# A change to a kernel

A Trainium2 kernel in raw Bass. Each change is traced through the code before it is run; then its result is given, and at the end why.

## The inputs

From the reference program:

~~~python
D_MODEL = 1024
BATCH = 1
SEQ = 256
DEPTH = 2
GRID_W = 64
CTX_LEN = 256
N_MIXERS = 3
MOD_CHUNKS = 6
NORM_EPS = 1e-6
SGU_CHUNK = 128
SGU_WIDTH = 2 * D_MODEL
SGU_GROUPS = 8
SGU_GROUP_DIM = SGU_WIDTH // SGU_GROUPS
POOL_WINDOWS = (2, 4, 8, 16)
POOL_WIDTH = D_MODEL
POOL_GROUPS = len(POOL_WINDOWS)
POOL_GROUP_DIM = POOL_WIDTH // POOL_GROUPS
HEAD_DIM = 128
N_Q_HEADS = D_MODEL // HEAD_DIM
N_KV_HEADS = 2
Q_PER_KV = N_Q_HEADS // N_KV_HEADS
AXIS_DIM = HEAD_DIM // 2
ROPE_THETA = 10000.0
ATTN_BLOCK = 128
PEER_HEADS = 8
PEER_KEYS = 128
PEER_EXPERTS = PEER_KEYS * PEER_KEYS
PEER_TOPK = 16
PEER_QDIM = 256
PEER_HALF = PEER_QDIM // 2
PEER_CHUNK = 128
kernel_name = 'hybrid_diffusion_sgu_pool_gqa_peer'
_drawn_inputs = setup_inputs
def setup_inputs(seed: int = 0) -> dict:
    key = jax.random.key(seed)
    ks = iter(jax.random.split(key, 32))
    def nrm(shape, scale):
        return jax.random.normal(next(ks), shape, jnp.float32) * scale
    d = D_MODEL
    n_sgu = len(range(0, DEPTH, N_MIXERS))
    n_pool = len(range(1, DEPTH, N_MIXERS))
    n_attn = len(range(2, DEPTH, N_MIXERS))
    qkv_w = (N_Q_HEADS + 2 * N_KV_HEADS) * HEAD_DIM
    return {
        'x': nrm((BATCH, SEQ, d), 1.0),
        'c': nrm((BATCH, d), 1.0),
        'ctx': nrm((BATCH, CTX_LEN, d), 1.0),
        'c_ctx': nrm((d,), 1.0),
        'ada_w': nrm((DEPTH, d, MOD_CHUNKS * d), 0.5 * d ** -0.5),
        'ada_b': nrm((DEPTH, MOD_CHUNKS * d), 0.02),
        'norm1_g': 1.0 + nrm((DEPTH, d), 0.05),
        'norm2_g': 1.0 + nrm((DEPTH, d), 0.05),
        'sgu_w_in': nrm((n_sgu, d, 2 * SGU_WIDTH), d ** -0.5),
        'sgu_v_gain': 1.0 + nrm((n_sgu, SGU_WIDTH), 0.05),
        'sgu_w_s': nrm((n_sgu, SGU_GROUPS, SGU_CHUNK, SGU_CHUNK), SGU_CHUNK ** -0.5),
        'sgu_b_s': 1.0 + nrm((n_sgu, SGU_GROUPS, SGU_CHUNK), 0.05),
        'sgu_w_out': nrm((n_sgu, SGU_WIDTH, d), SGU_WIDTH ** -0.5),
        'pool_w_in': nrm((n_pool, d, POOL_WIDTH), d ** -0.5),
        'pool_w_grp': nrm((n_pool, POOL_GROUPS, POOL_GROUP_DIM, POOL_GROUP_DIM), POOL_GROUP_DIM ** -0.5),
        'pool_scale': 1.0 + nrm((n_pool, POOL_WIDTH), 0.05),
        'pool_w_out': nrm((n_pool, POOL_WIDTH, d), POOL_WIDTH ** -0.5),
        'attn_w_qkv': nrm((n_attn, d, qkv_w), d ** -0.5),
        'attn_q_gain': 1.0 + nrm((n_attn, HEAD_DIM), 0.05),
        'attn_k_gain': 1.0 + nrm((n_attn, HEAD_DIM), 0.05),
        'attn_w_o': nrm((n_attn, N_Q_HEADS * HEAD_DIM, d), (N_Q_HEADS * HEAD_DIM) ** -0.5),
        'peer_w_q': nrm((DEPTH, d, PEER_HEADS * PEER_QDIM), d ** -0.5),
        'peer_k1': nrm((DEPTH, PEER_HEADS, PEER_KEYS, PEER_HALF), PEER_HALF ** -0.5),
        'peer_k2': nrm((DEPTH, PEER_HEADS, PEER_KEYS, PEER_HALF), PEER_HALF ** -0.5),
        'peer_u': nrm((DEPTH, PEER_EXPERTS, d), d ** -0.5),
        'peer_v': nrm((DEPTH, PEER_EXPERTS, d), PEER_HEADS ** -0.5),
        'final_gain': 1.0 + nrm((d,), 0.05),
    }
def setup_inputs(seed=0):
    import zlib
    import numpy as np
    out = dict(_drawn_inputs(seed))
    spreads = {}
    factors = {'norm2_g': 2.966, 'sgu_v_gain': 4.01, 'sgu_b_s': 4.168, 'pool_scale': 4.04}
    for name, (base, spread) in spreads.items():
        noise = np.random.default_rng([zlib.crc32(name.encode()), seed]).standard_normal(out[name].shape)
        drawn = base * np.exp(spread * noise) if base else spread * noise
        out[name] = __import__('jax').numpy.asarray(drawn.astype(out[name].dtype))
    for name, factor in factors.items():
        out[name] = (out[name] * factor).astype(out[name].dtype)
    return out
~~~

## The kernel

This version passes the check below. Parts that the changes do not touch are left out, as marked.

~~~python
from contextlib import ExitStack
import concourse.bass as bass
import numpy as np
from concourse import mybir
P = 128
D = 1024
KT = D // P
T = 256
TT = T // P
LAYERS = 2
CHUNKS = 6
EPS = 1e-6
SGU_W = 2048
SGU_FT = SGU_W // P
SGU_G = 8
HEADS = 8
KEYS = 128
# ... lines 18 to 22 left out
RAW = 4
# ... lines 24 to 30 left out
STREAM = [("w_v", 0, 16), ("w_u", 0, 16), ("w_out", 0, 16), ("w_q", 0, 16), ("u", 0, EXP_TILES), ("v", 0, EXP_TILES),
          ("p_in", 1, 8), ("p_out", 1, 8), ("w_q", 1, 16), ("u", 1, EXP_TILES), ("v", 1, EXP_TILES)]
BASE = {}
TOTAL = 0
for _name, _layer, _tiles in STREAM:
    BASE[_name, _layer] = TOTAL
    TOTAL += _tiles
def build(nc, xt_d, c_d, ada_d, adab_d, n1_d, n2_d, fg_d, w_in_d, vg_d, ws_d, bs_d, w_out_d, p_in_d, p_grp_d,
          ps_d, p_out_d, w_q_d, k1_d, k2_d, u_d, v_d, out_d):
# ... lines 40 to 43 left out
    stream_dram = {("w_v", 0): w_in_d[SGU_FT:2 * SGU_FT], ("w_u", 0): w_in_d[0:SGU_FT], ("w_out", 0): w_out_d,
                   ("p_in", 1): p_in_d, ("p_out", 1): p_out_d}
    for layer in range(LAYERS):
        stream_dram["w_q", layer] = w_q_d[layer]
        stream_dram["u", layer] = u_d[layer]
        stream_dram["v", layer] = v_d[layer]
    ctx = ExitStack()
    with ctx:
        def sb(name, shape, dt=fp32, at=None):
            return (at or ctx).enter_context(nc.sbuf_tensor(name, shape, dt))
        def sem(name):
            return ctx.enter_context(nc.semaphore(name))
# ... lines 56 to 82 left out
        mod = sb("mod", [P, LAYERS * CHUNKS * KT])
        adab = sb("adab", [P, LAYERS * CHUNKS * KT])
        n1 = sb("n1", [P, LAYERS * KT])
        n2 = sb("n2", [P, LAYERS * KT])
# ... lines 87 to 100 left out
        cond = sb("cond", [P, D])
        selG = sb("selG", [P, T, 2, 2], fp16)
        with ExitStack() as mix:
            UV = sb("UV", [P, 32, T], at=mix)
            gH = sb("gH", [P, SGU_FT, T], f32r, at=mix)
            gL = sb("gL", [P, SGU_FT, T], f32r, at=mix)
            vtok = sb("vtok", [P, TT, SGU_W], at=mix)
            sq = sb("sq", [P, KT, T], at=mix)
            hf = sb("hf", [P, KT, T], at=mix)
            bs = sb("bs", [P, SGU_G, P], at=mix)
            ws = sb("ws", [P, SGU_G, P], at=mix)
            keys = sb("keys", [P, 2, HEADS, KEYS], at=mix)
            Z = sb("Z", [P, KT, PAD + T + PAD], at=mix)
        with ExitStack() as sp_:
            sb("under_spare", [P, 72 * T], at=sp_)
            spare = sb("spare", [P, KT * P], at=sp_)
        with ExitStack() as ad:
            ada_f = [sb(f"ada_f{x}", [P, D], at=ad) for x in range(16)]
        front_raw = []
        for under, count in ((64, 4), (88, 2), (100, 3)):
            with ExitStack() as fr:
# ... lines 122 to 129 stand in the diff
        with ExitStack() as ad:
            ada_v = [sb(f"ada_v{x}", [P, D], at=ad) for x in range(4)]
        with ExitStack() as tk:
            sb("under_topk", [P, 80 * T], at=tk)
            S = sb("S", [P, TT, 2 * HEADS, KEYS], at=tk)
            top_v = sb("top_v", [P, TT, 2 * HEADS, TOPK], at=tk)
            top_i = sb("top_i", [P, TT, 2 * HEADS, TOPK], u32, at=tk)
            top_f = sb("top_f", [P, TT, 2 * HEADS, TOPK], bf16, at=tk)
            best = sb("best", [P, TT, HEADS, TOPK], at=tk)
            C = sb("C", [P, HEADS, TOPK * TOPK], at=tk)
            M = sb("M", [P, HK // 2, TOPK], bf16, at=tk)
# ... lines 141 to 147 left out
        with ExitStack() as oo:
            sb("under_otok", [P, 88 * T], at=oo)
            otok = sb("otok", [P, TT, D], at=oo)
        ring = [ctx.enter_context(nc.psum_tensor(f"ring{b}", [P, 512], fp32)) for b in range(BANKS)]
        O = [ctx.enter_context(nc.psum_tensor(f"O{b}", [P, 512], fp32)) for b in range(2)]
        O23 = ctx.enter_context(nc.psum_tensor("O23", [P, D], fp32))
        O += [O23[:, 0:HALF], O23[:, HALF:]]
        s_first = sem("s_first")
        s_bias = sem("s_bias")
        s_x = sem("s_x")
        s_keys = sem("s_keys")
        s_small = sem("s_small")
# ... lines 160 to 165 stand in the diff
        s_sum = sem("s_sum")
        s_query = sem("s_query")
        s_query_sum = sem("s_query_sum")
        s_acc = sem("s_acc")
        s_row = sem("s_row")
        s_cond = sem("s_cond")
        s_filled = sem("s_filled")
        s_shift = sem("s_shift")
        s_raw = [sem(f"s_raw{x}") for x in range(RAW)]
        s_h = sem("s_h")
        s_l0 = sem("s_l0")
# ... lines 177 to 235 left out
        def modcol(layer, chunk, j=0, n=KT):
            at = (layer * CHUNKS + chunk) * KT + j
            return mod[:, at:at + n]
        wsn = sq[:, :, :].rearrange("p a b -> p (a b)").rearrange("p (c n) -> p c n", c=TT)
        MIX_AT = {3: (0, 1), 4: (2, 3), 5: (4, 5), 6: (6, 7), 8: (8, 9), 11: (10, 11), 13: (12, 13), 14: (14, 15)}
        HIGH_AT = {8: (0, 1), 9: (2, 3), 10: (4, 5), 11: (6, 7), 12: (8,), 13: (9, 10), 14: (11,), 15: (12, 13)}
        LOW_AT = {9: (0, 1), 10: (2, 3), 11: (4, 5), 12: (6, 7), 13: (8,), 14: (9, 10), 15: (11,)}
        bias_loads = [(adab[:, :], adab_d), (n1[:, :], n1_d)]
        small_loads = [(n2[:, :], n2_d), (fg[:, :], fg_d), (vg[:, :], vg_d), (ps[:, :], ps_d), (bs[:, :, :], bs_d),
                       (ws[:, :, :], ws_d)]
        BIAS, SMALL = 16 * len(bias_loads), 16 * len(small_loads)
# ... lines 247 to 252 stand in the diff
        BLOCK_GROUPS = 3
        FRONT_RAW = range(3, 12)
        def raw_count(t):
            skipped = sum(x % RAW == t % RAW for x in FRONT_RAW)
            return 16 * (t // RAW + 1) - (16 * skipped if t >= FRONT_RAW.stop else 0)
        BLOCK_TILES = 4 * BLOCK_GROUPS
        V_LO, V_HI = BAND, 124
        W_V, W_U, W_OUT = BASE["w_v", 0], BASE["w_u", 0], BASE["w_out", 0]
        ACT_EVACS = 32
        QUERY_NARROW, QUERY_WIDE = 3, 13
        ACT_PER_LAYER = QUERY_NARROW + EXP_TILES
# ... lines 264 to 271 left out
        for n, us in enumerate(STEP_US):
            clock += us
            while tile < BAND - 4 and FIRST_SUM_US + (tile - NARROW) * TILE_US <= clock:
                SUMS_AFTER.setdefault(n, []).append(tile)
                clock, tile = clock + SUM_US, tile + 1
        SUMS_REST = range(tile, BAND)
        GATE_UNIT = 2.0 ** 14
        HALVES = (0, BASE["p_in", 1] - BASE["u", 0])
        BY_POOL = (BASE["u", 0], BASE["u", 1] - SEARCH)
        WHOLE = (BASE["u", 0] + SEARCH, BASE["u", 1] + SEARCH - (BASE["p_in", 1] - BASE["u", 0] - SEARCH))
        @block.sync
        def _(sp):
            def load(src, base, i, s, first=False):
                if not first:
# ... lines 286 to 294 stand in the diff
            def load_gate(t):
                if t in FRONT_RAW:
                    sp.dma_start(front_raw[t - 3][:, :], stream_dram["w_v", 0][t]).then_inc(s_fraw[t - 3], 16)
                else:
                    if t >= RAW:
                        sp.wait_ge(s_pe, t - RAW + 1)
                    sp.dma_start(raw[t % RAW][:, :], stream_dram["w_v", 0][t]).then_inc(s_raw[t % RAW], 16)
            def load_ada_v(x, k):
                sp.wait_ge(s_acc, KT * x + (ADA_V0 + k - 3))
                sp.dma_start(ada_v[k % 4][:, :], ada_d[ds(KT * x + (ADA_V0 + k), 1)]).then_inc(s_ada[k % 4], 16)
            sp.dma_start(csT[:, :], c_d).then_inc(s_first, 16)
            sp.dma_start(XT[:, :, :], xt_d).then_inc(s_x, 16)
            for g in range(4):
                if g == 0:
                    load_gate(0)
                load_front(4 * g)
                load_front(4 * g + 1)
                load_gate(3 * g + (g == 0))
                load_front(4 * g + 2)
                load_front(4 * g + 3)
# ... lines 315 to 340 stand in the diff
                done = 0
                if name == "w_q":
# ... lines 343 to 348 stand in the diff
                    sp.wait_ge(s_raw[0], raw_count(base))
                    sp.dma_start(spare[:, :], src[4]).then_inc(s_raw[0], 16)
                    for s in range(1, 4):
                        load(src, base, 1, s)
                    done = 8
                if name == "u":
                    with sp.Fori(0, BAND // 4) as i:
                        for s in range(4):
                            load(src, base, i, s)
                    for k in range(KT):
                        for s in range(4):
                            load(src, base, BAND // 4 + k, s)
                        if k == 0:
                            sp.wait_ge(s_sel, layer + 1)
                        load_ada(ada_u, ADA_U[layer] + k)
                    done = BAND + 4 * KT
                if (name, layer) == ("v", 0):
                    with sp.Fori(0, V_LO // 4) as i:
                        for s in range(4):
                            load(src, base, i, s)
                    with sp.Fori(0, (V_HI - V_LO) // 12) as x:
                        for s in range(12):
                            load(src, base, 3 * x + V_LO // 4, s)
# ... lines 372 to 374 left out
                with sp.Fori(done // 4, tiles // 4) as i:
                    for s in range(4):
                        load(src, base, i, s)
            for p in range(4):
                sp.wait_ge(s_hf, p + 1)
                sp.dma_start(out_d[:, 2 * p:2 * p + 2, :], hf[:, 2 * p:2 * p + 2, :]).then_inc(s_out, 16)
            sp.wait_ge(s_out, 64)
        @block.gpsimd
        def _(pool):
            pool.memset(ident[:, :], 0.0).then_inc(s_const, 1)
            pool.memset(mean_w[:, :], 1.0 / D).then_inc(s_const, 1)
# ... lines 386 to 391 left out
            def low_second(base, i, s, n=1, place=None):
                pool.wait_ge(s_h, 4 * i + (base + s + 1))
                nc.gpsimd.tensor_tensor(wL[s % RAW][:, HALF:], (place or raw[s % RAW])[:, HALF:],
                                        wH[s % RAW][:, HALF:].bitcast(fp32), ALU.subtract).then_inc(s_l1, n)
            def low_early(s, n=1):
                pool.wait_ge(s_h, W_OUT + s + 1)
                for at in range(0, D, 2 * P):
# ... lines 399 to 404 left out
            def front_low(t):
                pool.wait_ge(s_h, t + 1)
                for at in (0, HALF):
                    src = front_raw[t - 3] if t in FRONT_RAW else raw[t % RAW]
                    nc.gpsimd.tensor_tensor(wL[t % RAW][:, at:at + HALF], src[:, at:at + HALF],
# ... lines 410 to 414 left out
            for layer in range(LAYERS):
                base, end = (0, BASE["p_in", 1])[layer], BASE["u", layer]
# ... lines 417 to 430 left out
                for t in range(16):
                    low_second(BASE["w_q", layer], 0, t, place=spare if t == 4 else None)
# ... lines 433 to 435 left out
                if layer == 0:
                    pool.wait_ge(s_h, BASE["p_in", 1] + 3)
                    pool.wait_ge(s_acc, ADA_U1)
                    pool.dma_start(UV[:, 0:8, :], p_grp_d).then_inc(s_late, 16)
                    pool.wait_ge(s_pe, BASE["v", 0] + 116)
                    pool.dma_start(keys[:, 0], k1_d[1]).then_inc(s_late, 16)
                    pool.dma_start(keys[:, 1], k2_d[1]).then_inc(s_late, 16)
        @block.scalar
        def _(act):
            def split_high(base, i, s, place=None):
                act.wait_ge(s_raw[s % RAW], 16 * i + raw_count(base + s))
                nc.scalar.activation(wH[s % RAW][:, :], (place or raw[s % RAW])[:, :], ACT.Copy).then_inc(s_h, 1)
            def ahead(base, i, s):
                split_high(base, i, s + 3)
# ... lines 450 to 466 left out
            def gated_high(f, count):
                act.wait_ge(s_gf, count)
# ... lines 469 to 473 left out
            for dst, src in bias_loads:
                act.dma_start(dst, src).then_inc(s_bias, 16)
# ... lines 476 to 487 left out
            def front_h(k):
                act.wait_ge(s_acc, 2 * k + 1)
                nc.scalar.activation(gs[:, 0, k:k + 1], modcol(0, 1, k, 1), ACT.Identity, scale=n1[:, k:k + 1],
                                     bias=adab[:, KT + k:KT + k + 1]).then_inc(s_gain, 1)
                act.wait_ge(s_acc, 2 * k + 2)
# ... lines 493 to 496 left out
            def front_high(t):
                if t in FRONT_RAW:
# ... lines 499 to 501 left out
                    nc.scalar.activation(wH[t % RAW][:, :], front_raw[t - 3][:, :], ACT.Copy).then_inc(s_h, 1)
# ... lines 503 to 514 left out
            for layer in range(LAYERS):
                if layer == 0:
# ... lines 517 to 534 left out
                    for g in range(3):
                        tokens_squared(g)
                        split_high(W_U, 0, g)
                    tokens_out(3)
                    for t in range(16):
                        ahead(W_U, t // 4, t % 4)
# ... lines 541 to 545 left out
                        act.wait_ge(s_pe, W_U + t + 1)
# ... lines 547 to 550 left out
                    ahead(W_OUT, 0, 0)
                    gated_high(15, 16)
                    act.wait_ge(s_small, SMALL)
# ... lines 554 to 556 left out
                    for j in range(KT):
                        for kk in range(2):
                            if 0 < 2 * j + kk < 15:
                                ahead(W_OUT, j // 2, 2 * (j % 2) + kk)
# ... lines 561 to 567 left out
                else:
                    base = BASE["p_in", 1]
# ... lines 570 to 607 left out
                    for j in range(KT):
                        if 1 < j < KT - 1:
                            ahead(base, j // 4, j % 4)
# ... lines 611 to 613 left out
                        if j == 1:
                            ahead(base, 0, 1)
# ... lines 616 to 618 left out
                for t in range(16):
# ... lines 620 to 622 left out
                    else:
                        ahead(BASE["w_q", layer], t // 4, t % 4)
# ... lines 625 to 629 left out
                def experts(lo, hi):
                    with act.Fori(lo // 4, hi // 4) as i:
                        for s in range(4):
                            ahead(BASE["u", layer], i, s)
# ... lines 634 to 639 left out
                def search_experts(lo, hi, first=False):
                    with act.Fori(lo // 4, hi // 4) as i:
                        for s in range(4):
                            if not first or s == 3:
                                act.wait_ge(s_sum, 4 * i + (wide_before(layer, s) - 2))
                            ahead(BASE["u", layer], i, s)
                            if not first or s == 3:
# ... lines 647 to 653 left out
                search_experts(NARROW, NARROW + 4, first=True)
                search_experts(NARROW + 4, 40)
                for t in range(40, 44):
                    ahead(BASE["u", layer], t // 4, t % 4)
# ... lines 658 to 671 left out
                def wide_experts(lo, hi):
                    with act.Fori(lo // 4, hi // 4) as i:
                        for s in range(4):
                            act.wait_ge(s_sum, 4 * i + wide_before(layer, BAND + s))
                            ahead(BASE["u", layer] + BAND, i, s)
# ... lines 677 to 684 left out
                act.wait_ge(s_acc, ADA_U[layer] + KT)
                wide_experts(104 - BAND, BAND - 4)
                def split_gated(i, s, first=False):
                    if not first:
# ... lines 689 to 692 left out
                for s in range(4):
                    if s == 3:
                        act.wait_ge(s_gated, NGRP * (2 * layer + 1))
                        split_gated(0, 0, first=True)
                        split_gated(0, 1, first=True)
                    act.wait_ge(s_sum, wide_before(layer, BAND + 4 * last + s))
                    gelu(last, s - 1)
                    ahead(BASE["u", layer] + BAND, last, s)
# ... lines 701 to 708 left out
                split_gated(0, 2, first=True)
# ... lines 710 to 718 left out
                    split_gated(last, s + 3)
                with act.Fori(last + 1, 31) as i:
                    for s in range(4):
                        ahead_gated(i, s)
                warm_root()
                ahead_gated(31, 0)
                if layer < LAYERS - 1:
                    for s in (1, 2):
                        ahead(base, 31, s)
                act.wait_ge(s_half, layer + 1)
                for tt in range(TT):
# ... lines 730 to 740 stand in the diff
            steps = [0]
            def step(ins):
                steps[0] += 1
                ins.then_inc(s_vstep, 1)
                return steps[0]
            def after(n):
                dve.wait_ge(s_vstep, n)
            def low_first(base, i, s, n=1, place=None):
                width = D if base < W_OUT and base + 4 * i + s < W_OUT else HALF
                dve.wait_ge(s_h, 4 * i + (base + s + 1))
                nc.vector.tensor_tensor(wL[s % RAW][:, 0:width], (place or raw[s % RAW])[:, 0:width],
                                        wH[s % RAW][:, 0:width].bitcast(fp32), ALU.subtract).then_inc(s_l0, n)
# ... lines 753 to 760 left out
            def ahead(base, i, s):
                low_first(base, i, s + 2)
            def ahead_whole(base, i, s):
                low_tile(base, i, s + 2)
            def add_ada(tile, at):
                nc.vector.scalar_tensor_tensor(tile[:, :], tile[:, :], 1.0, cond[:, :], ALU.mult, ALU.mult,
                                               accum_out=mod[:, at:at + 1]).then_inc(s_acc, 1)
            def add_ada_psum(tile, at):
                both = O23[:, :]
                nc.vector.scalar_tensor_tensor(tile[:, :], tile[:, :], 1.0, both, ALU.mult, ALU.mult,
                                               accum_out=mod[:, at:at + 1]).then_inc(s_acc, 1)
# ... lines 772 to 780 stand in the diff
                last = step(nc.vector.tensor_tensor(mod[:, lo:hi], mod[:, lo:hi], adab[:, lo:hi], ALU.add))
                after(last)
                if unit is not None:
                    last = step(nc.vector.tensor_scalar(mod[:, lo:hi], mod[:, lo:hi], unit, None, ALU.mult))
                for m in norms:
                    gain = (n1, n2)[m % 2]
                    last = step(nc.vector.scalar_tensor_tensor(gs[:, m, :], modcol(m // 2, 3 * (m % 2) + 1), 1.0,
                                                               gain[:, m // 2 * KT:m // 2 * KT + KT], ALU.add, ALU.mult))
                after(last)
            def inverse_root(n):
# ... lines 791 to 795 left out
            def low_h(n, k):
                dve.wait_ge(s_hH, KT * n + k + 1)
                nc.vector.scalar_tensor_tensor(hL[:, k, :], sq[:, k, :], modcol(n // 2, 3 * (n % 2), k, 1),
                                               hH[:, k, :].bitcast(fp32), ALU.add, ALU.subtract).then_inc(s_hin, 1)
            def norm(n):
# ... lines 801 to 804 left out
                        ins = nc.vector.scalar_tensor_tensor(hf[:, k, :], XT[:, k, :], fg[:, k:k + 1], O[2][:, 0:T], ALU.mult,
                                                             ALU.mult)
                        if k % 2:
                            ins.then_inc(s_hf, 1)
                    return
                scaled(n, 0)
                scaled(n, 1)
                for k in range(KT):
                    low_h(n, k)
                    if k + 2 < KT:
# ... lines 815 to 820 stand in the diff
            dve.wait_ge(s_const, 5)
            nc.vector.tensor_copy(iota_b[:, :], iota[:, :])
            def window(x):
                return vtok[:, 1, x * T:x * T + T]
            def window_ready(g):
                def ends(row):
                    return row.rearrange("p (b e) -> p b e", e=PAD)[:, 0:T // PAD:T // PAD - 1, :]
                place, hi_t, lo_t = window(0), ends(window(1)), ends(window(2))
                if g == PG - 1:
                    step(nc.vector.tensor_scalar(place[:, 0:P], iota_b[:, :], 0.0, None, ALU.add))
                    after(step(nc.vector.tensor_scalar(place[:, P:T], iota_b[:, :], float(P), None, ALU.add)))
# ... lines 832 to 834 left out
                step(nc.vector.tensor_scalar(hi_t, ends(place), half, float(T), ALU.add, ALU.min))
                after(step(nc.vector.tensor_scalar(lo_t, ends(place), -half, 0.0, ALU.add, ALU.max)))
                after(step(nc.vector.tensor_tensor(hi_t, hi_t, lo_t, ALU.subtract)))
                step(nc.vector.reciprocal(ends(window(3 + g)), hi_t))
            nc.vector.memset(tick[:, 1:2], 0.0).then_inc(s_bank_v, 4)
            nc.vector.memset(tick[:, 2:3], 0.0).then_inc(s_bank_a, 4)
            dve.wait_ge(s_bias, BIAS)
            nc.vector.scalar_tensor_tensor(adab[:, KT:2 * KT], adab[:, KT:2 * KT], 1.0, n1[:, 0:KT], ALU.add, ALU.mult)\
                .then_inc(s_unit, 1)
            dve.wait_ge(s_cond, 2)
            def rooted(k):
                return step(nc.vector.tensor_tensor(sq[:, k, :], XT[:, k, :], O[1][:, 0:T], ALU.mult))
            for k in range(KT):
# ... lines 848 to 860 stand in the diff
                    dve.wait_ge(s_rstd, 1)
                if k < 2:
                    last = rooted(k)
                after(last)
                dve.wait_ge(s_gain, 2 * k + 1)
                nc.vector.tensor_scalar(sq[:, k, :], sq[:, k, :], gs[:, 0, k:k + 1], None, ALU.mult).then_inc(s_xn, 1)
            low_h(0, KT - 1)
# ... lines 868 to 874 stand in the diff
            for layer in range(LAYERS):
                if layer == 0:
                    def gate_tile(f):
                        dve.wait_ge(s_mixed, f + 1)
                        g = f // (SGU_FT // SGU_G)
                        nc.vector.scalar_tensor_tensor(
                            hf[:, f % 8, :].rearrange("p (c t) -> p c t", c=TT),
                            O[f % 4][:, 0:T].rearrange("p (c t) -> p c t", c=TT), vg[:, f:f + 1],
                            bs[:, g:g + 1, :].to_broadcast([P, TT, P]), ALU.mult, ALU.add).then_inc(s_sv, 1)
                    def gate_by(f):
                        dve.wait_ge(s_sv, f + 1)
                        dve.wait_ge(s_bank_a, 4 + SGU_FT + f + 1)
                        nc.vector.tensor_tensor(UV[:, SGU_FT + f, :], hf[:, f % 8, :], UV[:, f, :], ALU.mult)\
                            .then_inc(s_gf, 1)
                    def gated_low(f):
                        dve.wait_ge(s_gH, f + 1)
                        nc.vector.tensor_tensor(gL[:, f, :], UV[:, SGU_FT + f, :], gH[:, f, :].bitcast(fp32),
                                                ALU.subtract).then_inc(s_gL, 1)
# ... lines 893 to 900 stand in the diff
                            nc.vector.tensor_reduce(ssum[:, :], ssq[:, :].rearrange("p (c f) -> p c f", c=TT), AX.X,
                                                    ALU.add).then_inc(s_ssq, 1)
                        if t == 1:
                            dve.wait_ge(s_small, SMALL)
                            dve.wait_ge(s_vstd, 1)
                            after(step(nc.vector.reciprocal(ssum[:, :], vstd[:, :])))
                            for c in range(TT):
                                nc.vector.tensor_scalar(wsn[:, c, :], ws[:, :, :].rearrange("p g t -> p (g t)"),
                                                        ssum[:, c:c + 1], None, ALU.mult).then_inc(s_vn, 1)
                        if t == 10:
# ... lines 911 to 918 left out
                            gated_low(f)
                    gate_by(14)
                    gated_low(12)
                    gate_by(15)
                    gated_low(13)
                    gated_low(14)
                    gated_low(15)
                    dve.wait_ge(s_filled, 2)
                    for j in range(KT):
                        for s in range(2):
# ... lines 929 to 935 stand in the diff
                        dve.wait_ge(s_pe, W_OUT + 4 * (j // 2) + 3 + j % 2)
                        residual(0, 2, j, ring[j % 4]).then_inc(s_bank_v, 1)
                else:
                    base = BASE["p_in", 1]
                    W = PAD + T + PAD
                    step(nc.vector.memset(Z[:, :, 0:PAD], 0.0))
                    after(step(nc.vector.memset(Z[:, :, PAD + T:], 0.0)))
                    lev = [hf[:, :, :].rearrange("p a b -> p (a b)")[:, a * 2 * W:(a + 1) * 2 * W]
                           .rearrange("p (c w) -> p c w", c=2) for a in range(2)]
                    def pooled_low(n):
# ... lines 946 to 966 left out
                    def low_both(t):
                        i, s = t // 4, t % 4
                        low_first(base, i, s)
# ... lines 970 to 973 left out
                    low_first(base, 0, 3)
# ... lines 975 to 990 left out
                    for j in range(KT):
                        if j < KT - 2:
                            low_both(KT + j + 2)
                        else:
                            low_first(base, 4, j - KT + 2)
# ... lines 996 to 1018 left out
                for t in range(16):
                    if t == 2:
                        low_first(BASE["w_q", layer], 0, 4, place=spare)
                    elif 0 < t < 14:
                        ahead(BASE["w_q", layer], t // 4, t % 4)
# ... lines 1024 to 1029 left out
                def topk_step(n):
# ... lines 1031 to 1034 left out
                    elif n < 39:
# ... lines 1036 to 1045 left out
                    elif n == 39:
# ... lines 1047 to 1049 left out
                    elif n == 40:
                        step(nc.vector.tensor_scalar(pos_ab[:, 1], pos[:, :, :, :].rearrange("p t h k -> p t (h k)"), 15, None,
                                                     ALU.bitwise_and))
                    elif n == 41:
# ... lines 1054 to 1058 left out
                    elif n == 42:
# ... lines 1060 to 1062 left out
                    elif n == 43:
                        step(nc.vector.tensor_copy(top_f[:, :, :, :], top_i[:, :, :, :]))
                        after(steps[0])
                    elif n < 68:
# ... lines 1067 to 1075 left out
                        elif part == 1:
# ... lines 1077 to 1095 left out
                def one_hot(i, x, band, first=False):
                    nc.vector.tensor_tensor(oneB[x][:, :, :].rearrange("p t (n two) -> p t n two", two=2),
                                            pairs(iota_b[:, :], KEYS), keys_of_tokens(i, x, 1, KEYS), ALU.is_equal)
                    if layer or band or x or not first:
# ... lines 1100 to 1115 left out
                def gate_step(i, s, band, first=False, last=False):
                    if s == 0:
                        one_hot(i, 0, band, first)
                        if last:
                            times_gates(i, 0, band)
                    if s == 1:
                        if not last:
                            times_gates(i, 0, band)
                        if not first:
# ... lines 1125 to 1171 left out
                for s in range(4):
# ... lines 1173 to 1177 left out
                    gate_step(0, s, 0, first=True)
                for i in range(1, KT + 1):
# ... lines 1180 to 1183 left out
                    ada_tile(ada_u, ADA_U[layer] + i - 1)
# ... lines 1185 to 1210 left out
                for s in range(4):
                    ahead_gated(0, s)
                    gate_step(0, s, 1, first=True)
# ... lines 1214 to 1226 left out
                if layer == 0:
                    for x in range(5):
                        for s in range(12):
                            ahead_gated(3 * x + V_LO // 4 + s // 4, s % 4)
                            if s in ADA_SLOTS:
                                ada_tile(ada_v, ADA_V0 + KT * x + ADA_SLOTS.index(s))
# ... lines 1233 to 1237 left out
                            ahead_gated(i, s)
                for s in range(4):
                    if s < 2:
                        ahead_gated(31, s)
                    elif layer == 0:
                        ahead(base, 31, s)
                if layer == 0:
                    modulations(6, 11, (2, 3))
                dve.wait_ge(s_pe, base + EXP_TILES)
                nc.vector.tensor_copy(otok[:, 0, 512:1024], O[1][:, :]).then_inc(s_oc_v, 1)
                for j in range(KT):
# ... lines 1249 to 1256 stand in the diff
            mm = nc.tensor.matmul
            def tile_product(base, i, s, bank, xH, xL, k0=0, first=True, last=True, pairs=None, whole=None, by_pool=None):
                if whole is not None:
                    pe.wait_ge(s_low, 4 * i + (base - WHOLE[whole] + s + 1))
                if by_pool is not None:
                    pe.wait_ge(s_low_p, 4 * i + (base - BY_POOL[by_pool] + s + 1))
                for k in range(KT):
                    if base == W_OUT and k == 0:
                        pe.wait_ge(s_l1, 4 * i + (base + s + 1))
                    elif whole is None and by_pool is None and base != W_OUT and k % 4 == 0 and (k == 0 or base > W_OUT):
                        pe.wait_ge((s_l0, s_l1)[k // 4], 4 * i + (base - HALVES[base >= BASE["p_in", 1]] + s + 1))
# ... lines 1268 to 1270 left out
                    mm(bank[:, 0:T], a, xH[:, k0 + k, :], start=(first and k == 0), stop=False)
# ... lines 1272 to 1274 left out
            def first_tiles(base, n, emptied, before, count):
# ... lines 1276 to 1282 left out
                def weights(half, tiles):
                    pe.wait_ge((s_l0, s_l1)[half], base - HALVES[base >= BASE["p_in", 1]] + tiles)
                for t in range(count):
                    pe.wait_ge(emptied, before + t + 1)
                for k in range(KT):
# ... lines 1288 to 1292 left out
                    if count > 2 and k > 3:
# ... lines 1294 to 1300 left out
                if count > 2:
# ... lines 1302 to 1305 left out
            def gate_block(g, s, kk):
# ... lines 1307 to 1312 left out
                elif kk == 0:
# ... lines 1314 to 1357 left out
            def group_product(n):
                f = POOL_ORDER[n]
                pe.wait_ge(s_pooled, n // 2 + 1)
                if n in (4, 5):
                    pe.wait_ge(s_bank_v, 4 + KT + n + 3)
                if n > 5:
                    pe.wait_ge(s_gL, SGU_FT + n - 5)
                wg = UV[:, 0:8, :].rearrange("p a b -> p (a b)")
                for kk in range(2):
                    at, k = (2 * f + kk) * P, f // 2 * 2 + kk
                    ins = mm(pool_bank(n)[:, 0:T], wg[:, at:at + P], vtok[:, 0, k * T:k * T + T],
# ... lines 1369 to 1374 stand in the diff
                    pe.wait_ge(s_query_sum, QUERY_WIDE * layer + j - QUERY_NARROW + 1)
                b = j // 4
                if b > 1 and j % 4 == 0:
                    pe.wait_ge(s_scc, 8 * layer + 2 * (b - 1))
                for tt in range(TT):
                    ins = mm(score_bank(b, tt)[:, j % 4 * P:j % 4 * P + P], UV[:, j, tt * P:tt * P + P],
                             keys[:, j % 2, j // 2, :], start=True, stop=True)
                    if j % 4 == 3:
                        ins.then_inc(s_sc, 1)
            pe.wait_ge(s_const, 5)
            pe.wait_ge(s_silu, 1)
# ... lines 1386 to 1396 left out
            for layer in range(LAYERS):
                if layer == 0:
# ... lines 1399 to 1410 left out
                    pe.wait_ge(s_acc, ADA_FRONT)
# ... lines 1412 to 1415 left out
                    for t in range(16):
                        pe.wait_ge(s_bank_a, (6, 8, 10, 12)[t] if t < 4 else 16 + t + 1)
                        tile_product(W_U, t // 4, t % 4, ring[t % 4], hH, hL)
                        for f in MIX_AT.get(t, ()):
                            mix_tile(f)
                    for t in range(2 * KT):
# ... lines 1422 to 1427 left out
                        tile_product(W_OUT, i, s, ring[j % 4], gH, gL, KT * kk, first=(kk == 0), last=(kk == 1),
# ... lines 1429 to 1433 left out
                else:
                    def in_tile(j):
                        pe.wait_ge(s_bank_v, KT + j + 1)
                        tile_product(BASE["p_in", 1], j // 4, j % 4, ring[j % 4], hH, hL)
# ... lines 1438 to 1449 left out
                    first_tiles(BASE["p_in", 1], 2, s_bank_v, KT, 3)
# ... lines 1451 to 1461 left out
                    group_product(5)
                    for j in range(2):
                        pe.wait_ge(s_bank_v, 2 * KT + j + 1)
                        out_blocks(j, 0, 4)
                    group_product(6)
                    group_product(7)
                    for lo in (4, 6):
                        for j in range(2):
                            out_blocks(j, lo, lo + 2)
                    for j in range(2, KT):
# ... lines 1472 to 1479 stand in the diff
                    pe.wait_ge(s_acc, ADA_U0)
                keep_clock(4, O[3])
                mean(n, KT - 1)
                keep_clock(4, O[3])
                spread(n)
                keep_clock(5)
                before = ACT_EVACS + ACT_PER_LAYER * layer + QUERY_NARROW
                def bank_free(t):
                    if t < QUERY_NARROW + 4:
                        pe.wait_ge(s_bank_a, before - QUERY_NARROW + t + 1)
# ... lines 1490 to 1523 left out
                def search_tiles(lo, hi, first=False):
                    with pe.Fori(lo // 4, hi // 4) as i:
                        for s in range(4):
                            if first:
# ... lines 1528 to 1531 left out
                search_tiles(NARROW, NARROW + 4, first=True)
# ... lines 1533 to 1539 left out
                def grid_step(i, s, band, first=False, last=False):
                    if s == 0 and not first:
# ... lines 1542 to 1546 left out
                def banded(i, first=False, last=False):
                    for s in range(4):
                        pe.wait_ge(s_sum, 4 * i + (wide_before(layer, BAND + s) - 3))
                        wide_product(BASE["u", layer] + BAND, i, s, ring[s], s_low, WHOLE[layer])
                        grid_step(i, s, 0, first, last)
                banded(0, first=True)
# ... lines 1553 to 1556 left out
                def values(i, s, first=False, last=False):
                    pe.wait_ge(s_gL2, 4 * i + (layer * EXP_TILES + s + 1))
                    pe.wait_ge(s_low, 4 * i + (base - WHOLE[layer] + s + 1))
                    for half in range(2):
                        high = wH[s][:, half * HALF:half * HALF + HALF]
                        low = wL[s][:, half * HALF:half * HALF + HALF]
                        for tt in range(TT):
# ... lines 1564 to 1566 left out
                            mm(o[:, :], a, high, start=first, stop=False)
# ... lines 1568 to 1572 left out
                for s in range(4):
                    values(0, s, first=(s == 0))
                    if s == 1:
                        pe.wait_ge(s_bank_a, 4 + ACT_EVACS + ACT_PER_LAYER * (layer + 1))
                    grid_step(0, s, 1, first=True)
# ... lines 1578 to 1613 left out
def kernel(**inputs):
# ... lines 1615 to 1621 left out
    arrays = {
        "xt": np.ascontiguousarray(a["x"][0].reshape(T, KT, P).transpose(2, 1, 0)),
        "c": cols(a["c"]),
        "ada": np.ascontiguousarray(a["ada_w"].reshape(LAYERS, D, CHUNKS, KT, P).transpose(0, 2, 3, 4, 1)
                                    .reshape(LAYERS * CHUNKS * KT, P, D)),
# ... lines 1627 to 1634 left out
        "w_out": np.ascontiguousarray(tiles_of(a["sgu_w_out"][0], 2).reshape(KT // 2, 2, 2, P, D)
                                      .transpose(0, 2, 1, 3, 4).reshape(2 * KT, P, D)),
        "p_in": tiles_of(a["pool_w_in"][0], 1)[POOL_ORDER],
# ... lines 1638 to 1640 left out
        "p_out": tiles_of(a["pool_w_out"][0].reshape(KT, P, D)[POOL_ORDER].reshape(D, D), 1),
        "w_q": np.stack([tiles_of(a["peer_w_q"][i], 1) for i in range(LAYERS)]),
        "k1": np.ascontiguousarray(a["peer_k1"].transpose(0, 3, 1, 2)),
        "k2": np.ascontiguousarray(a["peer_k2"].transpose(0, 3, 1, 2)),
        "u": np.ascontiguousarray(a["peer_u"].reshape(LAYERS, EXP_TILES, P, KT, P).transpose(0, 1, 4, 3, 2)
                                  .reshape(LAYERS, EXP_TILES, P, KT * P)),
        "v": a["peer_v"].reshape(LAYERS, EXP_TILES, P, D),
# ... lines 1648 to 1654 left out
    return r.results[0]["out_t"].transpose(2, 1, 0).reshape(1, T, D)
~~~

## The check

Each version is built for the chip and then run in the instruction-level simulator with its race detector on. The run must end, and the outputs must be finite and agree with the reference within bounds. A version can fail by a data race, a semaphore race, a deadlock, NaN or inf, wrong values, a read of memory that it has not written, or a refusal by the build. The simulator fills memory that was never written with NaN and refuses most reads of bytes that still belong to an earlier tile.

## Change 1, to the kernel above

~~~diff
--- before.py
+++ after.py
@@ -122,8 +122,8 @@
                 sb(f"under_front{under}", [P, under * T], at=fr)
                 front_raw += [sb(f"front_raw{under}_{x}", [P, D], at=fr) for x in range(count)]
         with ExitStack() as ad:
-            sb("under_ada_m", [P, 112 * T], at=ad)
-            ada_m = [sb(f"ada_m{x}", [P, D], at=ad) for x in range(4)]
+            sb("under_ada_m", [P, 100 * T], at=ad)
+            ada_m = [sb(f"ada_m{x}", [P, D], at=ad) for x in range(7)]
         with ExitStack() as ad:
             sb("under_ada_u", [P, 112 * T], at=ad)
             ada_u = [sb(f"ada_u{x}", [P, D], at=ad) for x in range(2)]
@@ -160,6 +160,7 @@
         s_const = sem("s_const")
         s_silu = sem("s_silu")
         s_ada = [sem(f"s_ada{x}") for x in range(4)]
+        s_gates = [sem(f"s_gates{x}") for x in range(7)]
         s_front = [sem(f"s_front{x}") for x in range(16)]
         s_half = sem("s_half")
         s_hl = sem("s_hl")
@@ -247,6 +248,11 @@
         NORMS = 2 * LAYERS + 1
         ADA_FRONT, ADA_U0, ADA_V0, ADA_U1 = 2 * KT, 5 * KT, 6 * KT, 11 * KT
         ADA_U = (ADA_U0, ADA_U1)
+        U_LOADS = (0, 2, 3, 4, 5, 6, 8, 9, 10, 11, 12, 13, 14)
+        U_ADA = (0, 1, 2, 4, 5, 6, 7, 8)
+        OUT_LOADS = (4, 6, 8, 10, 12)
+        def gate_slot(m):
+            return (m - ADA_FRONT + 3) % 7
         ADA_END = 12 * KT
         ADA_SLOTS = tuple(s for s in range(12) if s % 3 < 2)
         OUT_ADA = (1,) * 12 + (0,) * 4
@@ -286,9 +292,12 @@
                     sp.wait_ge(s_pe, 4 * i + (base + s - 3))
                 tile = src[s] if first else src[ds(4 * i + s, 1)]
                 sp.dma_start(raw[s % RAW][:, :], tile).then_inc(s_raw[s % RAW], 16)
-            def load_ada(place, m, first=False):
-                if not first:
-                    sp.wait_ge(s_acc, m - len(place) + 1)
+            def load_early(m):
+                if m >= ADA_FRONT + 4:
+                    sp.wait_ge(s_acc, m - 7 + 1)
+                sp.dma_start(ada_m[gate_slot(m)][:, :], ada_d[m]).then_inc(s_gates[gate_slot(m)], 16)
+            def load_ada(place, m):
+                sp.wait_ge(s_acc, m - len(place) + 1)
                 sp.dma_start(place[m % len(place)][:, :], ada_d[m]).then_inc(s_ada[m % 4], 16)
             def load_front(n):
                 sp.dma_start(ada_f[n][:, :], ada_d[n // 2 + (KT, 0)[n % 2]]).then_inc(s_front[n], 16)
@@ -315,26 +324,25 @@
                 if g:
                     load_gate(3 * g + 1)
                 load_gate(3 * g + 2)
-            m = ADA_FRONT
+            for m in range(ADA_FRONT, ADA_FRONT + 4):
+                load_early(m)
+            for dst, src in small_loads:
+                sp.dma_start(dst, src).then_inc(s_small, 16)
             for t in range(BLOCK_TILES, 16):
                 load_gate(t)
-                load_ada(ada_m, m, first=True)
+            m = ADA_FRONT + 4
+            for t in range(2):
+                load_early(m)
                 m += 1
-            load(stream_dram["w_u", 0], W_U, 0, 0)
-            for dst, src in small_loads:
-                sp.dma_start(dst, src).then_inc(s_small, 16)
             for t in range(16):
-                if t:
-                    load(stream_dram["w_u", 0], W_U, t // 4, t % 4)
-                if t < 8 or t > 11:
-                    load_ada(ada_m, m)
+                load(stream_dram["w_u", 0], W_U, t // 4, t % 4)
+                if t in U_LOADS:
+                    load_early(m)
                     m += 1
-            sp.dma_start(keys[:, 0], k1_d[0]).then_inc(s_keys, 16)
-            sp.dma_start(keys[:, 1], k2_d[0]).then_inc(s_keys, 16)
             for t in range(16):
                 load(stream_dram["w_out", 0], W_OUT, t // 4, t % 4)
-                if 4 < t < 13:
-                    load_ada(ada_m, m)
+                if t in OUT_LOADS:
+                    load_early(m)
                     m += 1
             for name, layer, tiles in STREAM[3:]:
                 src, base = stream_dram[name, layer], BASE[name, layer]
@@ -343,6 +351,9 @@
                     for s in range(4):
                         load(src, base, 0, s)
                     if layer == 0:
+                        sp.wait_ge(s_acc, ADA_U0)
+                        sp.dma_start(keys[:, 0], k1_d[0]).then_inc(s_keys, 16)
+                        sp.dma_start(keys[:, 1], k2_d[0]).then_inc(s_keys, 16)
                         sp.wait_ge(s_mixed, SGU_FT)
                     else:
                         sp.wait_ge(s_pooled, PG)
@@ -730,11 +741,11 @@
                     nc.scalar.activation(otok[:, tt, 0:512], O[2 * tt][:, :], ACT.Copy).then_inc(s_oc_a, 1)
                 act.wait_ge(s_pe, base + EXP_TILES)
                 nc.scalar.activation(otok[:, 1, 512:1024], O[3][:, :], ACT.Copy).then_inc(s_oc_a, 1)
-                if layer < LAYERS - 1:
-                    ahead(base, 31, 3)
                 for j in range(KT):
                     act.wait_ge(s_res, KT * layer + j + 1)
                     square(j)
+                if layer < LAYERS - 1:
+                    ahead(base, 31, 3)
                 norm(2 * layer + 2)
         @block.vector
         def _(dve):
@@ -772,9 +783,12 @@
             def ada_front(n):
                 dve.wait_ge(s_front[n], 16)
                 add_ada_psum(ada_f[n], n // 2 + (KT, 0)[n % 2])
-            def ada_tile(place, m, psum=False):
-                dve.wait_ge(s_ada[m % 4], 16 * ((m - ADA_FRONT) // 4 + 1))
-                (add_ada_psum if psum else add_ada)(place[m % len(place)], m)
+            def ada_tile(place, m):
+                dve.wait_ge(s_ada[m % 4], 16 * ((m - ADA_U0) // 4 + 1))
+                add_ada(place[m % len(place)], m)
+            def ada_early(m, psum=False):
+                dve.wait_ge(s_gates[gate_slot(m)], 16 * ((m - ADA_FRONT + 3) // 7 + (gate_slot(m) > 2)))
+                (add_ada_psum if psum else add_ada)(ada_m[gate_slot(m)], m)
             def modulations(lo_chunk, hi_chunk, norms, unit=None):
                 lo, hi = lo_chunk * KT, hi_chunk * KT
                 dve.wait_ge(s_acc, hi)
@@ -815,6 +829,8 @@
                         scaled(n, k + 2)
                     if k == 3 and n % 2:
                         low_first(BASE["w_q", n // 2], 0, 2)
+                    if k == 3 and n == 2:
+                        low_first(BASE["p_in", 1], 0, 2)
             def residual(layer, chunk, j, bank, half=0):
                 return nc.vector.scalar_tensor_tensor(XT[:, j, :], bank[:, half * T:half * T + T],
                                                       modcol(layer, chunk, j, 1), XT[:, j, :], ALU.mult, ALU.add)
@@ -848,13 +864,12 @@
                 ada_front(2 * k)
                 if k == 0:
                     inverse_root(0)
-                elif k == 2:
+                else:
+                    low_h(0, k - 1)
+                if k == 2:
                     for j in range(2, KT):
                         last = rooted(j)
                     nc.vector.memset(tick[:, 0:1], 0.0).then_inc(s_rooted, 1)
-                    low_h(0, 1)
-                else:
-                    low_h(0, k - 1)
                 ada_front(2 * k + 1)
                 if k == 0:
                     dve.wait_ge(s_x, 16)
@@ -868,7 +883,7 @@
             m = ADA_FRONT
             for t in range(BLOCK_TILES, 16):
                 front_low(t)
-                ada_tile(ada_m, m)
+                ada_early(m)
                 m += 1
             low_first(W_U, 0, 0)
             low_first(W_U, 0, 1)
@@ -893,8 +908,8 @@
                     for t in range(16):
                         if t < 14:
                             ahead(W_U, t // 4, t % 4)
-                        if t < 8:
-                            ada_tile(ada_m, m)
+                        if t in U_ADA:
+                            ada_early(m)
                             m += 1
                         if t == 0:
                             dve.wait_ge(s_vc, 8)
@@ -929,7 +944,7 @@
                             if j == KT - 1:
                                 low_first(BASE["w_q", 0], 0, s, 17 if s == 0 else 1)
                             for _ in range(OUT_ADA[2 * j + s]):
-                                ada_tile(ada_m, m, psum=True)
+                                ada_early(m, psum=True)
                                 m += 1
                         if j == KT - 1:
                             modulations(3, 5, (1,))
@@ -1249,8 +1264,6 @@
                     if j % 2 == 0:
                         dve.wait_ge(s_ot, layer * 4 + j // 2 + 1)
                     residual(layer, 5, j, ring[j // 2], j % 2).then_inc(s_res, 1)
-                if layer == 0:
-                    low_first(base, 31, 6)
                 norm(2 * layer + 2)
         @block.tensor
         def _(pe):
@@ -1369,6 +1382,8 @@
                              start=(kk == 0), stop=(kk == 1))
                 ins.then_inc(s_pg, 1)
             def scores(layer, j):
+                if layer == 0 and j == 0:
+                    pe.wait_ge(s_keys, 32)
                 if j < QUERY_NARROW:
                     pe.wait_ge(s_bank_a, 4 + ACT_EVACS + ACT_PER_LAYER * layer + j + 1)
                 else:
@@ -1472,8 +1487,6 @@
                         pe.wait_ge(s_bank_v, 2 * KT + j + 1)
                         tile_product(BASE["p_out", 1], j // 4, j % 4, ring[j % 4], gH, gL)
                         mean(3, j - 2)
-                if layer == 0:
-                    pe.wait_ge(s_keys, 32)
                 n = 2 * layer + 1
                 mean(n, KT - 2)
                 if layer == 0:
~~~

### Trace

1. Hunks in order.
- `ada_m`: 4 tiles at 112·T become 7 tiles at 100·T.
- New semaphores `s_gates[0..6]`.
- New lists `U_LOADS`, `U_ADA`, `OUT_LOADS`, and `gate_slot(m)`.
- `load_early` is new; `load_ada` loses `first`.
- SP order: early tiles 16..19, then `small_loads`, then gates 12..15, then two early tiles, then the `w_u` and `w_out` loops. The layer-0 `keys` loads move into the `w_q` branch.
- ACT: `ahead(base, 31, 3)` moves behind the squares.
- DVE: `ada_tile` counts from `ADA_U0`; `ada_early` is new; a `low_first` moves into `norm`; `low_h(0, 1)` moves before the `rooted` loop; the loops use `ada_early`.
- PE: the `s_keys` wait moves into `scores`.

2. Address map, in units of T floats (1024 bytes a partition), from the start of `mix`.
- UV takes 0-32, gH 32-48, gL 48-64.
- `vtok` is 2·2048 floats, so 64-80. `sq` takes 80-88 and `hf` 88-96.
- `bs` is 8·128 floats = 4 units, 96-100. `ws` is the same size, 100-104.
- `keys` is 2·8·128 floats, 104-112. Z starts at 112.
- `front_raw` is 4 tiles at 64, 2 at 88 and 3 at 100. So `front_raw[6]` (gate tile 9) is 100-104, exactly `ws`; `front_raw[7]` and `[8]` lie on `keys`.
- New `ada_m` slot 0 is 100-104, also `ws`. Slots 1 and 2 lie on `keys`; slots 3..6 are the old place, 112-128.

3. Slot arithmetic. m=16,17,18,19 give slots 3,4,5,6; m=20,21,22 give 0,1,2; m=23 gives 3; m=39 gives 26 % 7 = 5. The count for m=16 is 16·(0+1) = 16. For m=20 it is 16·(1+0) = 16, and for m=23 it is 16·(1+1) = 32. Each matches that slot's load number. One semaphore per slot, with reuse behind `s_acc`, keeps two loads from sharing a count.

4. Do the tile counts agree? Loads: 4 + 2 + 13 + 5 = 24. Consumers: 4 + 8 + 12 = 24. Both cover m=16..39.

5. Can the `s_acc` waits in `load_early` deadlock? m=22 at t=0 wants 16. m=34 at t=14 wants 28, which DVE reaches at t=8 with m=27, already loaded. m=35 at `w_out` t=4 wants 29, given by m=28, the first ada of the output loop. m=39 wants 33, the fifth. No cycle appears in the printed lines.

6. Do early tiles 20..22 land on live `front_raw[6..8]`? `load_gate(15)` first does `sp.wait_ge(s_pe, t - RAW + 1)` with 12, so tiles 0..11 have been multiplied and their raw tiles were split before that. Loads 20..22 come after it on SP and are ordered against the front tiles.

7. Is the `ws` load ordered against `front_raw[6]`? In the old order `load(stream_dram["w_u", 0], W_U, 0, 0)` waited for `s_pe` >= 16 - 3 = 13 before `small_loads`. The new order puts `small_loads` before `load_gate(12)`. For g=3 the SP queue issues `load_gate(9)`, `load_gate(10)` and `load_gate(11)`; tiles in `FRONT_RAW` have no wait. `load_early(16)`..`(19)` have none, since `m >= ADA_FRONT + 4` is false. `load_front` has none, and gates 0..2 fail `t >= RAW`. So SP has waited on nothing at all when it issues `(ws[:, :, :], ws_d)` into bytes 100-104.

8. What else touches those bytes then? `load_gate(9)` writes them with `s_fraw[6]`. ACT reads them with `nc.scalar.activation(wH[t % RAW][:, :], front_raw[t - 3][:, :], ACT.Copy)`, and `front_low(9)` reads them too. No semaphore connects those reads to the `ws` DMA. The two DMAs are not ordered by sharing a queue either: the Trainium skill's DMA page says that same-queue DMAs complete without order and only the completion semaphore orders them. Even if the two writes were ordered, the ACT and subtraction reads would still race with the `ws` write. This is an unordered write against a write and against reads.

9. Does slot 0 also hurt `ws` later? `load_early(20)` runs after `load_gate(15)` and waits for `s_acc` >= 14. It waits neither for `s_small` nor for `s_vn`. DVE reads `ws` at t == 1 with `nc.vector.tensor_scalar(wsn[:, c, :], ws...`, after `ada_early(20)` at t=0 has used slot 0 as both input and output. So `ws` holds an ada product by that read if the DMAs land in issue order. This is a second conflict over the same bytes, and wrong values too.

10. `keys` in its new place: `sp.wait_ge(s_acc, ADA_U0)` is 40, so all early tiles in slots 1 and 2 are consumed. PE waits with `pe.wait_ge(s_keys, 32)` at j=0, before its first `keys` read. Closed.

11. `ada_u` over slots 3 and 4: m=40 waits for 39, and slot 3's last tile is m=37. m=41 waits for 40, and slot 4's last is m=38. `s_ada` counts: m=40 gives 1, and the earlier 24 loads no longer raise it. `load_ada_v` uses k % 4, equal to m % 4 because 48+8x divides by 4. Consistent.

12. End of layer 0: `low_first(base, 31, 6)` meant tile base+130, which is p_in tile 2. The new call `low_first(BASE["p_in", 1], 0, 2)` is the same tile and raises `s_l0` once. ACT splits it before its own `norm`, so the `s_h` wait can be met.

13. `low_h(0, 1)` now precedes the `rooted` loop at k=2. It wants `s_hH` 2, while `s_rooted` is raised afterwards. Whether ACT waits on `s_rooted` before that product is in left-out lines; no verdict rests on it.

14. Weighing: slot counts, semaphores and the `keys` move hold. The `ws` load is met first. It is issued with no wait over a front tile that is still being loaded and read, on every schedule, and the race detector is on. The overwrite of `ws` by tile 20 follows and would give wrong values, but later. The forecast is a data race.

Verdict before the run: it fails with a data race (chance of passing: 4 in 100).

### Result

The version failed with a data race.

~~~text
RaceCondition: Single-core race (core 0)
WRITE(ws) without proper synchronization with prior op WRITE(front_raw100_0) that updates s_fraw6 to 16, but this WRITE only waited on s_fraw6 >= 0. Both are SDMA packets (numbered per (queue, engine) ring, over the whole run, in the order their producers registered them): prior is packets on HWDGE queue of SP (qSPDynamicHW) engines 0,1,2,3,4,5,6,7,8,9,10,11,12,13,14,15 (#25 on engine 0); current is packets on HWDGE queue of SP (qSPDynamicHW) engines 0,1,2,3,4,5,6,7,8,9,10,11,12,13,14,15 (#39 on engine 0): same ring (engine 0), but no packet from #25 up to (not including) #39 carries DMB or WB [cut]
Prior Instruction I-77 :  SP DMACopy out=[dt.float32@front_raw100_0_set:[[1024, 128], [1, 1024]]] in=[dt.float32@in_w_in_set+3276800:[[1024, 128], [1, 1024]]] queue=qSPDynamicHW mode=Copy oob_is_err=True cce_op=AluOpType.bypass single_packet=False ant_dge_precooked=True  update:S[s_fraw6]+=16
Current Instruction I-91 :  SP DMACopy out=[dt.float32@ws_set:[[1024, 128], [1, 1024]]] in=[dt.float32@in_ws_set:[[1024, 128], [1, 1024]]] queue=qSPDynamicHW mode=Copy oob_is_err=True cce_op=AluOpType.bypass single_packet=False ant_dge_precooked=True  update:S[s_small]+=16
~~~

## Trying a fix

Steps 7 and 8 found this: `WRITE(ws)`, I-91, follows I-77's `front_raw100_0` with no wait on `s_fraw6`. The message is cut. Step 9's overlap needs mending too: slot 0 lies on live `ws`. Moving its load later is impossible, since tile 20 is consumed before `ws`, so six slots from 104·T are needed.

~~~diff
--- before.py
+++ after.py
@@ -123,6 +123,6 @@
                 front_raw += [sb(f"front_raw{under}_{x}", [P, D], at=fr) for x in range(count)]
         with ExitStack() as ad:
-            sb("under_ada_m", [P, 100 * T], at=ad)
-            ada_m = [sb(f"ada_m{x}", [P, D], at=ad) for x in range(7)]
+            sb("under_ada_m", [P, 104 * T], at=ad)
+            ada_m = [sb(f"ada_m{x}", [P, D], at=ad) for x in range(6)]
         with ExitStack() as ad:
             sb("under_ada_u", [P, 112 * T], at=ad)
@@ -161,5 +161,5 @@
         s_silu = sem("s_silu")
         s_ada = [sem(f"s_ada{x}") for x in range(4)]
-        s_gates = [sem(f"s_gates{x}") for x in range(7)]
+        s_gates = [sem(f"s_gates{x}") for x in range(6)]
         s_front = [sem(f"s_front{x}") for x in range(16)]
         s_half = sem("s_half")
@@ -249,9 +249,9 @@
         ADA_FRONT, ADA_U0, ADA_V0, ADA_U1 = 2 * KT, 5 * KT, 6 * KT, 11 * KT
         ADA_U = (ADA_U0, ADA_U1)
-        U_LOADS = (0, 2, 3, 4, 5, 6, 8, 9, 10, 11, 12, 13, 14)
+        U_LOADS = (0, 2, 3, 4, 5, 6, 8, 9, 10, 11, 12, 13)
         U_ADA = (0, 1, 2, 4, 5, 6, 7, 8)
-        OUT_LOADS = (4, 6, 8, 10, 12)
+        OUT_LOADS = (5, 6, 7, 8, 10, 12)
         def gate_slot(m):
-            return (m - ADA_FRONT + 3) % 7
+            return (m - ADA_FRONT + 2) % 6
         ADA_END = 12 * KT
         ADA_SLOTS = tuple(s for s in range(12) if s % 3 < 2)
@@ -295,5 +295,5 @@
             def load_early(m):
                 if m >= ADA_FRONT + 4:
-                    sp.wait_ge(s_acc, m - 7 + 1)
+                    sp.wait_ge(s_acc, m - 6 + 1)
                 sp.dma_start(ada_m[gate_slot(m)][:, :], ada_d[m]).then_inc(s_gates[gate_slot(m)], 16)
             def load_ada(place, m):
@@ -327,8 +327,8 @@
             for m in range(ADA_FRONT, ADA_FRONT + 4):
                 load_early(m)
+            for t in range(BLOCK_TILES, 16):
+                load_gate(t)
             for dst, src in small_loads:
                 sp.dma_start(dst, src).then_inc(s_small, 16)
-            for t in range(BLOCK_TILES, 16):
-                load_gate(t)
             m = ADA_FRONT + 4
             for t in range(2):
@@ -788,5 +788,5 @@
                 add_ada(place[m % len(place)], m)
             def ada_early(m, psum=False):
-                dve.wait_ge(s_gates[gate_slot(m)], 16 * ((m - ADA_FRONT + 3) // 7 + (gate_slot(m) > 2)))
+                dve.wait_ge(s_gates[gate_slot(m)], 16 * ((m - ADA_FRONT + 2) // 6 + (gate_slot(m) > 1)))
                 (add_ada_psum if psum else add_ada)(ada_m[gate_slot(m)], m)
             def modulations(lo_chunk, hi_chunk, norms, unit=None):
~~~

`load_gate(15)` waits for `s_pe` >= 12, so gate tile 9 is finished before `ws` is written, and six slots at 104-128 leave `ws` alone. Loads remain 4 + 2 + 12 + 6 = 24. Tile 33 wants `s_acc` 28, which the `w_u` loop reaches; tile 34 wants 29 at t=5, as before the change. The remaining risk is left-out code: the earlier `low_h(0, 1)` may deadlock, or another alias may race. Chance of passing: 77 in 100.

The patched version passed the check.

The pass confirms the new order and the six slots together; neither was run alone, and the patched version was not run on a chip. The patch cures the fault. It gives up slot seven and the small loads' place ahead of gates 12 to 15. "Moving its load later is impossible" is false of the load of `ws`, so six slots were not the only way: behind `s_acc` >= 21 that load could still precede the `ws` read, if slot 0's next load waited for `s_vn`. At t=5, tile 32, not 34, wanted 29 before the change.

## Why change 1 failed

The rule that decides the case is in the Trainium skill's DMA page: sharing a queue or ring does not order two writes; a wait on the first write's completion semaphore does, made by the issuing engine or reached through other engines' waits, as `s_pe` does here. Before the change the first `w_u` load's wait, `s_pe` >= 13, stood ahead of the small loads and protected `ws`. A chip is exposed too. Either write may land last, and the reads of gate tile 9 by `front_low` and by the `ACT.Copy` may meet `ws` data (not run).

The trace in hindsight. The forecast was right, and by the real cause. Steps 7 and 8 decided it, and both hold: the first walked SP's queue, the second refused to count the shared queue as an order.

Step 9's second fault, `ada_m` slot 0 over `ws`, follows from the code but no run shows it. The patched version does not have it, since `ada_m` starts at 104·T. Step 13 left a doubt resting on left-out lines. The patched version keeps `low_h(0, 1)` ahead of the `rooted` loop and passed, so that order neither deadlocks nor races in the check.

To carry over. When a load is moved earlier on its issuing queue, list the waits it used to stand behind, and check its destination bytes against every tensor laid over the same addresses that is still being filled or read.
